# A change to a kernel

A Trainium2 kernel in raw Bass. Each change is traced through the code before it is run; then its result is given, and at the end why.

## The inputs

From the reference program:

~~~python
D_MODEL = 1024
BATCH = 1
SEQ = 512
DEPTH = 1
CHUNK = 64
Q_BLOCK = 128
EPS = 1e-6
SB_HEADS = 8
SB_HEAD_DIM = 64
SB_WIDTH = SB_HEADS * SB_HEAD_DIM
MLA_HEADS = 8
MLA_NOPE_DIM = 64
MLA_ROPE_DIM = 32
MLA_V_DIM = 64
MLA_Q_LORA = 384
MLA_KV_LORA = 256
MLA_QK_DIM = MLA_NOPE_DIM + MLA_ROPE_DIM
MLA_WIDTH = MLA_HEADS * MLA_V_DIM
ROPE_THETA = 10000.0
N_BRANCH = 2
IN_SPLIT_SIZES = (SB_WIDTH, SB_WIDTH, SB_WIDTH, SB_WIDTH,
                  MLA_Q_LORA, MLA_KV_LORA, MLA_ROPE_DIM, MLA_WIDTH,
                  N_BRANCH * D_MODEL)
IN_COLS = sum(IN_SPLIT_SIZES)
DEPTH_2 = 2
N_MIXERS = 2
N_HEADS = 16
HEAD_DIM = D_MODEL // N_HEADS
CONV_WIDTH = 3
D_FF = 4 * D_MODEL
PLE_DIM = 256
N_ATTN = (DEPTH_2 + 1) // 2
N_CONV = DEPTH_2 // 2
RMS_EPS = 1e-6
NEG_INF = -1e30
_drawn_inputs = setup_inputs
def setup_inputs(seed=0):
    out = dict(first_inputs(seed))
    for name, value in second_inputs(seed + 1).items():
        if name != "x":
            out[name + "_2"] = value
    return out
def setup_inputs(seed=0):
    import zlib
    import numpy as np
    out = dict(_drawn_inputs(seed))
    spreads = {}
    factors = {'norm_in_g': 8.0, 'b_gate': 5.283, 'q_norm_g': 8.0, 'kv_norm_g': 8.0, 'norm_f_g': 4.138}
    for name, (base, spread) in spreads.items():
        noise = np.random.default_rng([zlib.crc32(name.encode()), seed]).standard_normal(out[name].shape)
        drawn = base * np.exp(spread * noise) if base else spread * noise
        out[name] = __import__('jax').numpy.asarray(drawn.astype(out[name].dtype))
    for name, factor in factors.items():
        out[name] = (out[name] * factor).astype(out[name].dtype)
    return out
~~~

## The kernel

This version passes the check below. Parts that the changes do not touch are left out, as marked.

~~~python
from contextlib import ExitStack
import concourse.bass as bass
import numpy as np
from concourse import mybir
F32 = mybir.dt.float32
F32R = mybir.dt.float32r
BF16 = mybir.dt.bfloat16
ALU = mybir.AluOpType
ACT = mybir.ActivationFunctionType
AX = mybir.AxisListType.X
P = 128
S = 512
D = 1024
KT = D // P
# ... lines 15 to 42 left out
    cols, width = const_offsets()
# ... lines 44 to 58 left out
    half = ROPE // 2
# ... lines 60 to 87 left out
        self.first = {}
# ... lines 89 to 105 left out
class Place:
    def __init__(self, tab, name, j, i=0, per=0, passes=1, ahead=0):
        assert per % 2 == 0
        self.tab, self.i, self.per, self.passes = tab, i, per, passes
        self.at = tab.first[name] + j + ahead
        self.slot = self.at % 2
        self.exists = self.at < tab.count
        self.u = self.at + per * i
    def column(self, column, v):
        step = 0
        if self.passes > 1 and self.per:
            step = column[v + self.per] - column[v]
            assert all(column[v + self.per * n] == column[v] + step * n for n in range(self.passes))
        return column[v] + step * self.i
    @property
    def landed(self):
        return self.column(self.tab.landed, self.at)
    @property
    def tile(self):
        return self.column(self.tab.tile, self.at)
    @property
    def bank(self):
        assert self.passes == 1 or not self.per or (self.tab.tile[self.at + self.per] - self.tab.tile[self.at]) % 4 == 0
        return self.tab.tile[self.at] % 4
    @property
    def freed(self):
        if self.at < 2:
            return None
        return self.tab.end[self.at - 2] if self.passes == 1 else self.column(self.tab.tile, self.at - 1)
# ... lines 135 to 137 left out
    def add(self, name, k=1):
        self.n[name] = self.n.get(name, 0) + k
        return self.n[name]
    def __getitem__(self, name):
        return self.n.get(name, 0)
def hybrid_block_kernel(nc, ins, out):
    tab = UnitTable()
    ccols, cwidth = const_offsets()
    ctx = ExitStack()
    with ctx:
        def sb(name, shape, dt=F32):
            return ctx.enter_context(nc.sbuf_tensor(name, shape, dt))
        def sem(name):
            return ctx.enter_context(nc.semaphore(name))
        raw = sb("raw_weights", [P, 2, UNIT])
        wsp = sb("split_weights", [P, 2, 2, UNIT], F32R)
        act_a = sb("act_a", [P, 2, KT, S], F32R)
# ... lines 155 to 167 left out
        tmp = sb("tmp", [P, 4, S])
        sq = sb("sq", [P, 2, S])
        ssum = sb("ssum", [P, S])
        rstd = sb("rstd", [P, S])
# ... lines 172 to 177 left out
        banks = [ctx.enter_context(nc.psum_tensor(f"bank{i}", [P, S], F32)) for i in range(8)]
        x_stash = nc.dram_tensor("x_stash", [P, KT * S], F32, kind="Internal").ap()
        ident = consts[:, ccols["ident"]]
        ones = consts[:, ccols["ones"]]
# ... lines 182 to 188 left out
        def wt(i):
            return work[:, bass.ds(i * S, S)]
# ... lines 191 to 200 left out
        w_split = sem("w_split")
# ... lines 202 to 206 left out
        tile_done = sem("tile_done")
        tile_read = sem("tile_read")
# ... lines 209 to 212 left out
        sq_done = sem("sq_done")
        sq_added = sem("sq_added")
        stat_done = sem("stat_done")
# ... lines 216 to 223 left out
        gate_out = sem("gate_out")
        gated = sem("gated")
# ... lines 226 to 244 left out
        forget_log = sem("forget_log")
        p_landed = sem("p_landed")
        proj_landed = sem("proj_landed")
        proj_hi = sem("proj_hi")
        proj_split = sem("proj_split")
        p_split = sem("p_split")
        p_ready = sem("p_ready")
        conv_y = sem("conv_y")
# ... lines 253 to 258 stand in the diff
        out_saved = sem("out_saved")
        ATT = {}
        STICK_ONLY = ("clipped", "softplus", "masked", "rows_added", "part_hi", "part_ready", "summed", "w_exp")
        SOFTMAX_ONLY = ("turned", "negmax", "pt_hi", "pt_ready", "w_begun", "v_hi", "v_staged", "sum_log", "sum_inverse",
                        "gated")
        for kind in ("sb", "mla", "fox"):
            ATT[kind] = {n: sem(f"{kind}_{n}") for n in (
                "stage_hi", "staged", "scores", "exp", "normed", "out", "gathered", "o_hi", "o_ready")
                + (STICK_ONLY if kind == "sb" else SOFTMAX_ONLY)}
# ... lines 268 to 274 left out
        conv_in = by_k(ins["w_conv_in_2"][0])
# ... lines 276 to 363 left out
        TOKENS = (slice(0, S // 2), slice(S // 2, S))
        OUT_PIECES = [(a, slice(0, D)) for a in range(3)] + [(3, slice(a, b)) for a, b in ((0, 512), (512, 768), (768, D))]
        LAST_SQUARE = 0
# ... lines 367 to 390 left out
        def _(sp):
            def load(pl, dst, src, first=True):
                if first and pl.at >= 2:
                    sp.wait_ge(w_split, pl.u - 1)
# ... lines 395 to 437 left out
            with sp.Fori(1, 2) as i:
                for j in range(2):
                    pl = Place(tab, "sb_qk", j, i, 2, 2)
                    sp.wait_ge(w_split, pl.u - 1)
# ... lines 442 to 519 left out
            def embed_gate(layer):
                gate = by_k(ins["w_ple_gate_2"][layer])
# ... lines 522 to 590 left out
            for piece, (a, cols) in enumerate(OUT_PIECES):
                sp.wait_ge(out_tile, piece + 1)
# ... lines 593 to 595 left out
        def _(pe):
            n = Steps()
            def weights(pl, hl, a, b):
                return wsp[:, pl.slot, hl, a:b]
            def bank(pl, m):
                return banks[(pl.bank + m) % 4]
            def empty(tile, m=0):
                if not isinstance(tile, int) or tile + m >= 4:
                    pe.wait_ge(tile_read, tile + m - 3)
            def three(dst, w, a, first, last, done=None):
                nc.tensor.matmul(dst, w[0], a[0], start=first, stop=False)
                nc.tensor.matmul(dst, w[0], a[1], start=False, stop=False)
                mm = nc.tensor.matmul(dst, w[1], a[0], start=False, stop=last)
                if done is not None:
                    mm.then_inc(done, 1)
            def unit(pl, k_tiles, width, m_tiles, x, ready=None, by_tile=False, start=0, whole=None, first_m=0):
                pe.wait_ge(w_split, pl.u + 1)
                end = whole or k_tiles
                order = [(k, m) for k in range(start, k_tiles) for m in range(first_m, m_tiles)]
                if by_tile:
                    order.sort(key=lambda km: km[1])
                for k, m in order:
                    if ready and m == 0:
                        pe.wait_ge(ready[0], ready[1] + k + 1)
                    if k == 0:
                        empty(pl.tile, m)
                    c = k * width + m * P
                    three(bank(pl, m)[:, :], [weights(pl, hl, c, c + P) for hl in (0, 1)],
                          [x(hl, k) for hl in (0, 1)], k == 0, k == end - 1, tile_done if k == end - 1 else None)
            def opening_units(name, ready, between):
                a, b = (Place(tab, name, u) for u in (0, 1))
                halves = n.add("halves", len(HALVED[name]))
                for part, (pl, half) in enumerate(((a, 0), (b, 0), (a, 1), (b, 1))):
                    if part == 1:
                        pe.wait_ge(half_split, halves)
                    elif half:
                        pe.wait_ge(w_split, pl.u + 1)
# ... lines 633 to 646 left out
            def first_units(name, ready):
# ... lines 648 to 650 left out
                for u, k in FIRST_UNITS:
# ... lines 652 to 656 left out
                    if k == (KT // 2 if u in halved else 0):
                        pe.wait_ge(w_split, pl.u + 1)
# ... lines 659 to 664 left out
            def beside(pl, share, read=None, ready=None, dst=banks[6:]):
                if share == 0:
                    pe.wait_ge(w_split, pl.u + 1)
                    pe.wait_ge(tile_read, pl.tile if read is None else read)
# ... lines 669 to 675 left out
            def unit_tokens(pl, k_tiles, x, cols, rhs):
                pe.wait_ge(w_split, pl.u + 1)
# ... lines 678 to 683 left out
            def from_a(hl, k):
# ... lines 685 to 689 left out
            def project(name, passes, x, ready=None, first=0):
                with pe.Fori(first, passes) as i:
                    for j in range(2):
                        unit(Place(tab, name, j, i, 2, passes), KT, 256, 2, x, ready if j == 0 else None, by_tile=j == 1)
# ... lines 694 to 696 left out
            def statistics(tiles):
                sum_over_features(tiles, tiles).then_inc(stat_done, 1)
# ... lines 699 to 701 left out
            def end_statistics():
                pe.wait_ge(sq_done, n["squares"])
                nc.tensor.matmul(banks[7][:, :], ones, sq[:, (n["squares"] - 1) % 2, :], start=False, stop=True)\
                    .then_inc(stat_done, 1)
                n.add("stat")
# ... lines 707 to 709 left out
            def sum_over_features(tiles, summed):
                pe.wait_ge(sq_added, n.add("sq", summed))
                if n["stat"]:
                    pe.wait_ge(rstd_ready, n["stat"])
                if n["turned"]:
                    pe.wait_ge(rstd_tok_ready, n["turned"])
                n.add("squares", tiles)
                return nc.tensor.matmul(banks[7][:, :], ones, ssum[:, :], start=True, stop=summed == tiles)
            def turn_rstd():
                pe.wait_ge(rstd_ready, n["stat"])
                for a in range(TT):
                    mm = nc.tensor.matmul(banks[7][:, a:a + 1], rstd[0:1, a * P:(a + 1) * P], ones[0:1, 0:1],
                                          start=a == 0, stop=a == TT - 1)
                mm.then_inc(rstd_turned, 1)
# ... lines 724 to 731 left out
            nc.tensor.transpose(first_bank(tile)[:, 0:8], vec_raw[0:8, 2, :], ident[0:8, 0:8]).then_inc(tile_done, 1)
            def turn_x(tiles):
                for k in tiles:
# ... lines 735 to 739 left out
                    tr.then_inc(tile_done, 1)
            def turn_between(part, k):
# ... lines 742 to 749 left out
                elif part == 2 and k == KT // 2:
# ... lines 751 to 753 left out
                    nc.tensor.transpose(first_bank(tile + 1 + KT)[:, 120:149], vec_raw[0:29, 1, :], ident[0:29, 0:29])\
                        .then_inc(tile_done, 1)
# ... lines 756 to 767 left out
            with pe.Fori(0, SB_HEADS // 2) as i:
                for hh in range(2):
# ... lines 770 to 773 left out
                    for kt in reversed(range(TT)):
                        c = min(kt * P, S - 2 * P)
                        for part in (2, 3):
                            mm = nc.tensor.matmul(banks[kt][:, c:S], qk(part)[:, kt * P:(kt + 1) * P], qk(0)[:, c:S],
                                                  start=part == 2, stop=part == 3)
                        mm.then_inc(A["scores"], 1)
# ... lines 780 to 809 left out
            pe.wait_ge(w_split, pl.u + 1)
# ... lines 811 to 824 left out
            pe.wait_ge(w_split, pl.u + 1)
# ... lines 826 to 837 left out
            def softmax_attention(kind, heads):
# ... lines 839 to 893 left out
                def beside_values(pl, share):
                    if share == 0:
                        pe.wait_ge(w_split, pl.u + 1)
# ... lines 897 to 934 left out
            def mixer_out(name, layer, x, ready):
                def turn_p():
                    pe.wait_ge(p_landed, 16 * (layer + 1))
                    for k in range(2):
# ... lines 939 to 942 left out
                        tr.then_inc(tile_done, 1)
                if layer == 0:
                    begun = sum(w == "g" for w, _ in steps(PE_LAST))
                    a, b = (Place(tab, name, j) for j in range(2))
                    b_banks = [bank(b, m) for m in range(2)]
# ... lines 948 to 960 left out
            def embed_project(following, layer):
# ... lines 962 to 964 left out
                for m in range(4):
                    empty(tile, m)
                    for k in range(2):
                        if (m, k) == (0, 1):
                            begin_statistics()
                            end_statistics()
                        c = k * 512 + m * P
                        three(banks[(tile + m) % 4][:, :], [projection(hl)[:, c:c + P] for hl in (0, 1)],
                              [head_qk[:, 2 * hl + k, :] for hl in (0, 1)], k == 0, k == 1, tile_done if k == 1 else None)
            def mlp(layer):
# ... lines 975 to 978 left out
                def chunk(i, first=False, last=False):
                    if first:
                        first_units(name, base)
                    for j in range(2 if first else 0, 8):
                        pl = Place(tab, name, j, i, 8, chunks)
                        if j < 4:
                            unit(pl, KT, 256, 2, from_a)
                        else:
                            unit(pl, KT, 256, 2, from_b, (hid_ready, hid + KT * i) if j == 4 else None,
                                 by_tile=last and j == 7)
                chunk(0, first=True)
                with pe.Fori(1, chunks - 1) as i:
                    chunk(i)
                chunk(chunks - 1, last=True)
            def embed_gate(layer):
# ... lines 994 to 1003 stand in the diff
                addends = iter(range(KT))
                def turn_x(tiles):
                    for _ in range(tiles):
                        turn_out(X + next(x_tiles))
                def turn_addend(tiles):
                    for _ in range(tiles):
                        k = next(addends)
                        pe.wait_ge(gained, k + 1)
                        turn_out(EG + k)
                pl = Place(tab, "ple_gate1", 2)
                turn_x(3)
                unit(pl, KT // 2, 256, 2, from_a, whole=KT)
                turn_x(3)
                unit(pl, KT, 256, 2, from_a, start=KT // 2)
# ... lines 1018 to 1020 left out
                unit(pl, KT, 256, 1, from_a)
# ... lines 1022 to 1027 left out
                done = n.add("squares", KT)
                for half in range(2):
                    pe.wait_ge(gained, KT + half)
                    turn_out(EG + KT - 1, half)
                    if half == 0:
                        pe.wait_ge(sq_added, n.add("sq", KT - 2))
                        pe.wait_ge(rstd_ready, n["stat"])
                        pe.wait_ge(sq_done, done)
                        token_sums(0, (0, 1, 2), pl)
                        token_sums(1, (0, 1), pl)
# ... lines 1038 to 1043 stand in the diff
                    if k == 0:
                        empty(pl.tile, 1 + half)
                    c = k * 256 + P
                    three(dst[:, TOKENS[half]], [weights(pl, hl, c, c + P) for hl in (0, 1)],
                          [act_a[:, hl, k, TOKENS[half]] for hl in (0, 1)], k == 0, k == KT - 1,
                          tile_done if k == KT - 1 else None)
            def turn_out(at, half=None):
                t = n.add("turned_out") - 1
                if t >= 3:
                    pe.wait_ge(out_taken, t - 2)
                for a in range(TT) if half is None else (2 * half, 2 * half + 1):
                    tr = nc.tensor.transpose(banks[4 + t % 3][:, a * P:(a + 1) * P], wt(at)[:, a * P:(a + 1) * P], ident)
                tr.then_inc(out_turned, 1)
            def token_sums(half, parts, pl):
                at = token_sums_at(pl, half)
                for part in parts:
                    squares = (ssum[:, :], sq[:, 1 - LAST_SQUARE, :], sq[:, LAST_SQUARE, :])[part]
                    for a in (2 * half, 2 * half + 1):
                        mm = nc.tensor.matmul(at[:, a:a + 1], squares[:, a * P:(a + 1) * P], ones[:, 0:1],
                                              start=part == 0 and a == 2 * half, stop=part == 2 and a == 2 * half + 1)
                if part == 2:
                    mm.then_inc(stat_done, 1)
            mixer_out("fox_out", 0, from_a, (ATT["fox"]["o_ready"], 0))
            mlp(0)
            embed_gate(0)
            first_units("conv_in", n.add("in", KT) - KT)
            for j in range(2, 12):
                unit(Place(tab, "conv_in", j), KT, 256, 2, from_a)
# ... lines 1072 to 1075 left out
        def _(act):
# ... lines 1077 to 1079 left out
            def split(pl):
# ... lines 1081 to 1083 left out
                if pl.freed is not None:
                    act.wait_ge(tile_done, pl.freed)
                nc.scalar.activation(wsp[:, pl.slot, 0, :], raw[:, pl.slot, :], ACT.Copy)\
                    .then_inc(w_hi, 1)
            def split_share(pl, share, begun):
                if share == 0:
                    act.wait_ge(raw_landed[pl.slot], pl.landed)
                    act.wait_ge(tile_done, pl.freed)
                cols = slice(share * UNIT // 2, (share + 1) * UNIT // 2)
                nc.scalar.activation(wsp[:, pl.slot, 0, cols], raw[:, pl.slot, cols], ACT.Copy)\
                    .then_inc(w_hi if share else begun, 1)
            def split_half(name, j, half):
                pl = Place(tab, name, j)
                cols = slice(half * UNIT // 2, (half + 1) * UNIT // 2)
                if name == "sb_qk" and half == 0:
# ... lines 1099 to 1105 stand in the diff
            def ahead(name, j, i=0, per=0, passes=1):
                split(Place(tab, name, j, i, per, passes, ahead=1))
            def square(src, k, parity):
                if not isinstance(k, int) or k >= 2:
                    act.wait_ge(sq_added, n["added"] + k - 1)
                nc.scalar.activation(sq[:, parity, :], src, ACT.Square).then_inc(sq_done, 1)
            def squared(tiles, last=False):
                n.add("added", tiles - last)
                n.add("squares", tiles)
            def norm_input(gain, order, following=None, meanwhile=None):
                base, x0 = n["in"], n["x"]
                for what, k in steps(order):
                    if what == "h":
                        act.wait_ge(x_ready, x0 + k + 1)
                        nc.scalar.activation(act_a[:, 0, k, :], wt(X + k), ACT.Copy, scale=col(gain + k))\
                            .then_inc(in_hi, 1)
                    elif what == "q":
                        square(wt(X + k), k, (n["squares"] + k) % 2)
                    elif what == "v":
                        split_half(following, k, 0)
                    elif what == "w":
                        if k in HALVED[following]:
                            split_half(following, k, 1)
# ... lines 1129 to 1133 left out
            def first_input():
                for what, k in steps(FIRST_ORDER):
                    if what == "h":
                        act.wait_ge(tile_done, 1 + k + 1)
                        act.wait_ge(tile_read, 1)
                        nc.scalar.activation(act_a[:, 0, k, :], first_bank(1 + k)[:, :], ACT.Copy, scale=col(G_IN + k))\
# ... lines 1140 to 1143 left out
                    elif what == "u":
                        act.wait_ge(quarter_landed[k], 16)
                        cols = slice(k * UNIT // 4, (k + 1) * UNIT // 4)
                        nc.scalar.activation(wsp[:, 0, 0, cols], raw[:, 0, cols], ACT.Copy).then_inc(quarter_hi, 1)
                    else:
                        split_half("sb_qk", k, "vw".index(what))
                n.add("in", KT)
                squared(KT)
            def make_rstd(dst, width):
                act.wait_ge(stat_done, n.add("stat"))
                nc.scalar.activation(dst, banks[7][:, :], ACT.Ln, bias=eps[:, :], scale=1.0 / width).then_inc(ln_done, 1)
                act.wait_ge(ln_done, n["stat"])
# ... lines 1156 to 1168 left out
                        square(wt(tiles_at + k), k, (n["squares"] + k) % 2)
# ... lines 1170 to 1206 left out
            for j in range(2):
# ... lines 1208 to 1212 left out
                for m in range(2):
# ... lines 1214 to 1216 left out
                    nc.scalar.activation(tmp[:, m, :], wt(TILES["sb"]["gate"] + 2 * j + m), ACT.Sigmoid).then_inc(gate_out, 1)
# ... lines 1218 to 1259 left out
            def output_hi(kind, k):
                if kind == "mla":
                    act.wait_ge(ATT[kind]["gated"], k + 1)
# ... lines 1263 to 1288 left out
            for m in range(4):
                nc.scalar.activation(wt(11 + m), wt(TILES["mla"]["gate"] + m), ACT.Sigmoid).then_inc(gate_out, 1)
# ... lines 1291 to 1300 left out
            for m in range(TT + MLA_HEADS):
                act.wait_ge(tile_done, pl.tile + m + 1)
                bank = banks[(pl.bank + m) % 4]
# ... lines 1304 to 1372 left out
            for k in range(KT):
# ... lines 1374 to 1376 left out
                nc.scalar.activation(act_a[:, 0, k, :], wt(Y_SB + k), ACT.Copy).then_inc(merged_hi, 1)
# ... lines 1378 to 1398 left out
            def split_projection(following):
                f = FILLERS.index(following)
                act.wait_ge(proj_landed, 16 * (f + 1))
                if f:
                    act.wait_ge(tile_done, tab.extra[FILLERS[f - 1]] + 4)
                nc.scalar.activation(projection(0), projection_raw(following), ACT.Copy).then_inc(proj_hi, 1)
            def embed_out(following, j, m):
                tile = tab.extra[following] + m
                act.wait_ge(tile_done, tile + 1)
# ... lines 1408 to 1416 left out
            def mlp(layer):
                chunks = D_FF // D
                name = f"mlp{layer}"
                def chunk(i, first=False, last=False):
                    for j in range(8):
# ... lines 1422 to 1428 left out
                        for m in range(2):
                            if j < 4:
                                pl = Place(tab, name, j, i, 8, chunks)
                                act.wait_ge(tile_read, pl.tile + m + 1)
                                nc.scalar.activation(act_b[:, 0, 2 * j + m, :], tmp[:, m, :], ACT.Square)\
                                    .then_inc(hid_hi, 1)
                            elif last:
# ... lines 1436 to 1438 left out
                                square(wt(16 + k), k, (n["squares"] + k) % 2)
# ... lines 1440 to 1444 left out
                split_half(f"ple_gate{layer}", 1, 0)
                make_rstd(banks[7][:, :], D)
                norm_input(G_NORM2 + 48 * layer + 32, HI_ORDER, following=f"ple_gate{layer}",
                           meanwhile=lambda m: embed_out(f"ple_gate{layer}", 1, m))
            def take_out(k, at, half=None):
                t = n.add("turned_out") - 1
                act.wait_ge(out_turned, t + 1)
                tiles = slice(0, TT) if half is None else slice(2 * half, 2 * half + 2)
# ... lines 1453 to 1455 left out
            def embed_gate(layer):
                name = f"ple_gate{layer}"
                for j in range(4):
                    if j == 0:
                        ahead(name, 1)
                        make_rstd(rstd[:, :], D)
# ... lines 1462 to 1466 left out
                        for k in range(3, 6):
                            take_out(k, OUT_X)
                    def sigmoid(m):
                        act.wait_ge(tile_read, pl.tile + m + 1)
                        nc.scalar.activation(tmp[:, 2 + m, :], tmp[:, m, :], ACT.Sigmoid).then_inc(gate_out, 1)
                    def square_gated(m):
                        act.wait_ge(gated, n.add("gated"))
                        k = 2 * j + m
                        square(wt(k), k, (n["squares"] + k) % 2)
                    def sigmoid_half(half):
                        act.wait_ge(tile_read, pl.tile + 2 + half)
                        nc.scalar.activation(tmp[:, 3, TOKENS[half]], tmp[:, 1, TOKENS[half]], ACT.Sigmoid).then_inc(gate_out, 1)
                    assert (n["squares"] + KT - 1) % 2 == LAST_SQUARE or layer == 0
                    def square_half(half):
                        act.wait_ge(gated, n.add("gated"))
                        act.wait_ge(sq_added, n["added"] + KT - 2)
                        nc.scalar.activation(sq[:, LAST_SQUARE, TOKENS[half]], wt(KT - 1)[:, TOKENS[half]], ACT.Square).then_inc(sq_done, 1)
                    def token_rstd(pl, half):
                        tiles = slice(2 * half, 2 * half + 2)
                        act.wait_ge(stat_done, n.add("stat"))
                        nc.scalar.activation(rstd_tok[:, tiles], token_sums_at(pl, half)[:, tiles], ACT.Ln, bias=eps[:, :],
                                             scale=1.0 / D).then_inc(ln_done, 1)
# ... lines 1489 to 1499 stand in the diff
                        for k in range(1, 3):
                            take_out(k, OUT_E)
                        square_gated(0)
                        take_out(3, OUT_E)
                        sigmoid_half(0)
                        take_out(4, OUT_E)
                        square_half(0)
                        take_out(5, OUT_E)
                        take_out(6, OUT_E)
# ... lines 1509 to 1514 left out
                        return
                    for m in range(2):
                        sigmoid(m)
                    for m in range(2):
                        square_gated(m)
                    if layer == 1:
                        for k in ((), (0, 1, 2), (6, 7))[j]:
                            take_out(k, OUT_X)
# ... lines 1523 to 1529 stand in the diff
            embed_gate(0)
            norm_input(G_NORM2 + 48, HI_ORDER, following="conv_in")
            for j in range(12):
                if j == 0:
                    ahead("conv_in", 1)
                    make_rstd(rstd[:, :], D)
                elif j > 1:
                    ahead("conv_in", j)
# ... lines 1538 to 1546 left out
        def _(dve):
# ... lines 1548 to 1552 left out
            def split(pl):
# ... lines 1554 to 1556 left out
                V.tensor_tensor(wsp[:, pl.slot, 1, :], raw[:, pl.slot, :], wsp[:, pl.slot, 0, :].bitcast(F32),
                                ALU.subtract).then_inc(w_split, 1)
            def split_share(pl, share, begun):
# ... lines 1560 to 1563 left out
                cols = slice(share * UNIT // 4, (share + 1) * UNIT // 4)
                lo = V.tensor_tensor(wsp[:, pl.slot, 1, cols], raw[:, pl.slot, cols], wsp[:, pl.slot, 0, cols].bitcast(F32),
                                     ALU.subtract)
                if share == 3:
                    lo.then_inc(w_split, 1)
            def split_half(name, j, half):
                pl = Place(tab, name, j)
                cols = slice(half * UNIT // 2, (half + 1) * UNIT // 2)
                dve.wait_ge(*((w_hi, pl.u + 1) if half else (half_hi, n.add("halves"))))
                V.tensor_tensor(wsp[:, pl.slot, 1, cols], raw[:, pl.slot, cols], wsp[:, pl.slot, 0, cols].bitcast(F32),
                                ALU.subtract).then_inc(w_split if half else half_split, 1)
            def ahead(name, j, i=0, per=0, passes=1):
                split(Place(tab, name, j, i, per, passes, ahead=1))
            def third_after_norm(name):
                dve.wait_ge(w_split, Place(tab, name, 1).u + 1)
                ahead(name, 1)
            def done(pl, m=0):
                dve.wait_ge(tile_done, pl.tile + m + 1)
                return banks[(pl.bank + m) % 4]
            def scaled(dst, pl, m=0):
                V.tensor_tensor(dst, done(pl, m)[:, :], rstd[:, :], ALU.mult).then_inc(tile_read, 1)
            def wait_rstd(k=1):
                dve.wait_ge(rstd_ready, n.add("stat", k))
# ... lines 1587 to 1595 left out
            def add_normed(tiles_at, gain, next_gain, following):
                wait_rstd()
                def scale(k):
                    V.scalar_tensor_tensor(out=banks[SCALED + k % 2][:, :], in0=wt(tiles_at + k), scalar=col(gain + k),
                                           in1=banks[7][:, :], op0=ALU.mult, op1=ALU.mult).then_inc(out_scaled, 1)
                def add(k):
                    dve.wait_ge(out_scaled, n["scaled"] + k + 1)
                    V.tensor_tensor(wt(X + k), banks[SCALED + k % 2][:, :], wt(X + k), ALU.add).then_inc(x_ready, 1)
# ... lines 1604 to 1613 left out
            def project(name, passes, tiles_at, factor=True, first=0):
                with dve.Fori(first, passes) as i:
                    for j in range(2):
                        ahead(name, j, i, 2, passes)
                        pl = Place(tab, name, j, i, 2, passes)
                        for m in range(2):
                            dst = wt(tiles_at + 4 * i + 2 * j + m)
                            if factor:
                                scaled(dst, pl, m)
                            else:
                                V.tensor_copy(dst, done(pl, m)[:, :]).then_inc(tile_read, 1)
            def values_out(name, j, at, width, i=0, per=0, passes=1):
                pl = Place(tab, name, j, i, per, passes)
                ahead(name, j, i, per, passes)
                for a in range(TT):
                    c = at * S + a * width + 256 * j
                    V.tensor_scalar(work[:, bass.ds(c + 256 * per * i, 256)], done(pl, a)[:, 0:256],
                                    rstd_tok[:, a:a + 1], None, ALU.mult).then_inc(tile_read, 1)
# ... lines 1632 to 1641 left out
            dve.wait_ge(tile_done, tile + 1)
# ... lines 1643 to 1657 left out
            dve.wait_ge(tile_done, tile + KT + 1)
# ... lines 1659 to 1680 left out
            def silu(at, sigmoid):
                dve.wait_ge(gate_out, n.add("gate"))
                V.tensor_tensor(wt(at), wt(at), sigmoid, ALU.mult).then_inc(silu_done, 1)
# ... lines 1684 to 1722 left out
            def beside_out(dst, pl, m):
                dve.wait_ge(tile_done, pl.tile + m + 1)
                V.tensor_tensor(dst, banks[6 + m][:, :], rstd[:, :], ALU.mult).then_inc(tile_read, 1)
            def gather(kind, i, hh):
# ... lines 1727 to 1730 left out
                if kind != "sb":
                    dve.wait_ge(A["sum_inverse"], 2 * i + hh + 1)
                    V.tensor_tensor(dst, src, sum_inverse(hh), ALU.mult).then_inc(A["gathered"], 1)
                    if kind == "mla" and hh == 1:
                        dve.wait_ge(A["gathered"], FREE + 2 * i + 2)
                        V.tensor_tensor(output_tile(kind, i), output_tile(kind, i), wt(TILES[kind]["gate"] + i), ALU.mult)\
                            .then_inc(A["gated"], 1)
                else:
                    V.tensor_tensor(dst, src, wt(TILES[kind]["gate"] + i)[rows, :], ALU.mult).then_inc(A["gathered"], 1)
# ... lines 1740 to 1798 left out
            V.tensor_tensor(tmp[64:96, 2, :], done(pl, 1)[0:32, :], rstd[0:32, :], ALU.mult).then_inc(tile_read, 1)
            def gated_output(j):
                pl = Place(tab, "o_sb", j)
                for m in range(4):
                    k = 4 * j + m
                    dve.wait_ge(branch_gate, k + 1)
                    V.tensor_tensor(wt(Y_SB + k), done(pl, m)[:, :], wt(Y_GATE0 + k), ALU.mult).then_inc(tile_read, 1)
            def normed_latents(tiles, factor):
                wait_rstd()
                for k in tiles:
                    c = wt(LATENTS[k])
                    V.scalar_tensor_tensor(out=c, in0=c, scalar=col((G_Q if k < 3 else G_KV - 3) + k), in1=factor,
                                           op0=ALU.mult, op1=ALU.mult).then_inc(c_normed, 1)
# ... lines 1812 to 1819 left out
            V.tensor_tensor(tmp[64:96, 3, :], tmp[96:128, 2, :], rope[96:128, :], ALU.mult).then_inc(dve_step, 1)
            V.tensor_tensor(tmp[64:96, 2, :], tmp[64:96, 2, :], rope[64:96, :], ALU.mult).then_inc(dve_step, 1)
# ... lines 1822 to 1831 left out
            for j in range(2):
# ... lines 1833 to 1835 left out
                for m in range(4):
                    dst = wt(TILES["mla"]["q"] + 4 * j + m)
                    bank, part = done(pl, m), tmp[64:96, m % 2, :]
                    V.tensor_tensor(dst[0:96, :], bank[0:96, :], rope[0:96, :], ALU.mult).then_inc(q_scaled, 1)
                    if 4 * j + m > 1:
                        dve.wait_ge(q_rotated, 4 * j + m - 1)
                    V.tensor_tensor(part, bank[96:128, :], rope[96:128, :], ALU.mult).then_inc(tile_read, 1)
                    if j == 1 and m == 0:
                        ahead("q_up", 1)
            def softmax_attention(kind, heads):
# ... lines 1846 to 1862 left out
                def values_beside_out(here, m):
                    dve.wait_ge(tile_done, here.tile + m + 1)
# ... lines 1865 to 1913 left out
            for j in range(2):
                pl = Place(tab, "o_mla", j)
                ahead("o_mla", j)
                for m in range(4):
                    k = 4 * j + m
                    dve.wait_ge(branch_gate, KT + k + 1)
                    V.tensor_tensor(wt(Y_GATE1 + k), done(pl, m)[:, :], wt(Y_GATE1 + k), ALU.mult).then_inc(tile_read, 1)
# ... lines 1921 to 1925 left out
            with dve.Fori(0, 2) as i:
                for j in range(2):
                    ahead("w_out", j, i, 2, 2)
                    pl = Place(tab, "w_out", j, i, 2, 2)
                    for m in range(2):
                        x = wt(X + 4 * i + 2 * j + m)
                        V.tensor_tensor(x, done(pl, m)[:, :], x, ALU.add).then_inc(tile_read, 1)
# ... lines 1933 to 1936 left out
            for what, k in steps(FINAL_ORDER):
                if what == "m":
                    V.scalar_tensor_tensor(out=wt(X + k), in0=wt(X + k), scalar=col(G_F + k), in1=banks[7][:, :],
                                           op0=ALU.mult, op1=ALU.mult).then_inc(x_ready, 1)
# ... lines 1941 to 1953 left out
            dve.wait_ge(tile_done, tile + 1)
            V.tensor_tensor(f, banks[tile % 4][0:FOX_HEADS, :], rstd[0:FOX_HEADS, :], ALU.mult).then_inc(tile_read, 1)
            dve.wait_ge(tile_read, tile + 1)
            chain(V.tensor_scalar(f, f, b_forget[:, :], None, ALU.add))
            V.tensor_scalar(t, f, -1.0, SOFTPLUS_LINEAR, ALU.mult, ALU.min).then_inc(decay_done, 1)
# ... lines 1959 to 1981 left out
            def mixer_end(name, layer):
                tile = tab.extra[name]
                for k in range(2):
                    dve.wait_ge(tile_done, tile + k + 1)
# ... lines 1986 to 1990 left out
                for j in range(4):
# ... lines 1992 to 1996 left out
                    for m in range(2):
                        if layer == 0 and j == 0:
                            dve.wait_ge(tile_done, pl.tile + m + 1)
# ... lines 2000 to 2005 left out
            def mlp(layer):
# ... lines 2007 to 2009 left out
                def chunk(i, first=False, last=False):
                    for j in range(8):
                        if last and j == 5:
                            split_projection(f"ple_gate{layer}")
# ... lines 2014 to 2020 left out
                        if j < 4:
                            h = hid + KT * i + 2 * j
                            for m in range(2):
                                V.scalar_tensor_tensor(out=tmp[:, m, :], in0=done(pl, m)[:, :], scalar=0.0,
                                                       in1=rstd[:, :], op0=ALU.max, op1=ALU.mult).then_inc(tile_read, 1)
                            for m in range(2):
                                dve.wait_ge(tile_read, pl.tile + m + 1)
                                V.tensor_tensor(tmp[:, 2 + m, :], tmp[:, m, :], tmp[:, m, :], ALU.mult)\
# ... lines 2029 to 2034 left out
                        else:
                            for m in range(2):
                                t = wt(16 + 2 * (j - 4) + m)
                                if first:
                                    V.tensor_copy(t, done(pl, m)[:, :]).then_inc(tile_read, 1)
                                else:
                                    V.tensor_tensor(t, done(pl, m)[:, :], t, ALU.add).then_inc(tile_read, 1)
# ... lines 2042 to 2046 left out
                split_half(f"ple_gate{layer}", 1, 0)
                add_normed(16, G_NORM2 + 48 * layer + 24, G_NORM2 + 48 * layer + 32, f"ple_gate{layer}")
            def embed_gate(layer):
                name = f"ple_gate{layer}"
                for j in range(4):
                    pl = Place(tab, name, j)
                    if j == 0:
                        third_after_norm(name)
                        wait_rstd()
# ... lines 2056 to 2061 stand in the diff
                    for m in range(2):
                        if late and m and layer == 1:
# ... lines 2064 to 2070 stand in the diff
                        if layer == 1:
# ... lines 2072 to 2079 stand in the diff
                    cols = TOKENS[half]
                    V.tensor_tensor(tmp[:, 1, cols], done(pl, 1 + half)[:, cols], rstd[:, cols], ALU.mult).then_inc(tile_read, 1)
                def gated_half(half):
                    cols = TOKENS[half]
                    dve.wait_ge(gate_out, n.add("gate"))
                    V.tensor_tensor(wt(k)[:, cols], wt(k)[:, cols], tmp[:, 3, cols], ALU.mult).then_inc(gated, 1)
                    dve.wait_ge(gated, 2 * KT + half)
                    if half:
                        V.tensor_tensor(sq[:, LAST_SQUARE, cols], wt(k)[:, cols], wt(k)[:, cols], ALU.mult).then_inc(sq_done, 1)
                    V.tensor_scalar(wt(EG + k)[:, cols], wt(k)[:, cols], col(G_NORM2 + 48 + 40 + k), None, ALU.mult)\
                        .then_inc(gained, 1)
                def out_rows(a, cols):
                    x, e = (token_major(at)[:, a, cols] for at in (OUT_X, OUT_E))
                    V.scalar_tensor_tensor(out=x, in0=e, scalar=rstd_tok[:, a:a + 1], in1=x, op0=ALU.mult, op1=ALU.add)\
                        .then_inc(out_tile, 1)
                scaled_half(0)
                gated_half(0)
                scaled_half(1)
                gated_half(1)
# ... lines 2099 to 2111 left out
            for j in range(12):
                pl = Place(tab, "conv_in", j)
                if j == 0:
                    third_after_norm("conv_in")
                    wait_rstd()
                elif j > 1:
                    ahead("conv_in", j)
                part, pair = j % 3, j // 3
                if part == 0:
                    for m in range(2):
                        scaled(wt(m), pl, m)
                elif part == 1:
                    for m in range(2):
                        scaled(tmp[:, m, :], pl, m)
                    dve.wait_ge(tile_read, pl.tile + 2)
                    for m in range(2):
                        V.tensor_tensor(padded[m][:, 2:S + 2], tmp[:, m, :], wt(m), ALU.mult).then_inc(dve_step, 1)
# ... lines 2129 to 2144 left out
                else:
# ... lines 2146 to 2148 left out
                    for m in range(2):
                        V.tensor_tensor(tmp[:, 2 + m, :], tmp[:, 2 + m, :], tmp[:, m, :], ALU.mult).then_inc(conv_y, 1)
# ... lines 2151 to 2159 left out
        def _(pool):
            n = Steps()
            def sum_squares(tiles, last=0):
                if n["stat"]:
                    pool.wait_ge(stat_done, n["stat"])
                n.add("stat")
                done = n.add("squares", tiles) - tiles
                added = n.add("added", tiles - last) - (tiles - last)
                def add(k, parity):
                    pool.wait_ge(sq_done, done + k + 1)
                    nc.gpsimd.tensor_tensor(ssum[:, :], ssum[:, :], sq[:, parity, :], ALU.add).then_inc(sq_added, 1)
                    pool.wait_ge(sq_added, added + k + 1)
                pool.wait_ge(sq_done, done + 2)
                nc.gpsimd.tensor_tensor(ssum[:, :], sq[:, 0, :], sq[:, 1, :], ALU.add).then_inc(sq_added, 2)
                pool.wait_ge(sq_added, added + 2)
# ... lines 2175 to 2183 left out
            with pool.Fori(0, SB_HEADS // 2) as i:
                for hh in range(2):
                    h = 2 * i + hh
                    for r in range(TT):
# ... lines 2188 to 2190 left out
                        nc.gpsimd.tensor_tensor(diagonal, diagonal, strict, ALU.mult).then_inc(A["masked"], 1)
# ... lines 2192 to 2232 left out
~~~

## The check

Each version is built for the chip and then run in the instruction-level simulator with its race detector on. The run must end, and the outputs must be finite and agree with the reference within bounds. A version can fail by a data race, a semaphore race, a deadlock, NaN or inf, wrong values, a read of memory that it has not written, or a refusal by the build. The simulator fills memory that was never written with NaN and refuses most reads of bytes that still belong to an earlier tile.

## Change 1, to the kernel above

~~~diff
--- before.py
+++ after.py
@@ -253,6 +253,12 @@
         conv_hi = sem("conv_hi")
         conv_ready = sem("conv_ready")
         gained = sem("gained")
+        gate_used = sem("gate_used")
+        half_tile = sem("half_tile")
+        half_scaled = sem("half_scaled")
+        half_sigmoid = sem("half_sigmoid")
+        half_gated = sem("half_gated")
+        half_square = sem("half_square")
         out_turned = sem("out_turned")
         out_taken = sem("out_taken")
         out_tile = sem("out_tile")
@@ -994,10 +1000,11 @@
                 embed_project(f"ple_gate{layer}", layer)
                 first_units(f"ple_gate{layer}", n.add("in", KT) - KT)
                 if layer == 0:
-                    project(f"ple_gate{layer}", 2, from_a, first=1)
+                    unit(Place(tab, "ple_gate0", 2), KT, 256, 2, from_a)
+                    gate_in_halves(Place(tab, "ple_gate0", 3))
                     begin_statistics()
                     keep_array_busy(S)
-                    end_statistics()
+                    end_in_halves()
                     keep_array_busy(S, S, S, S, S)
                     return
                 x_tiles = iter(range(KT))
@@ -1038,6 +1045,35 @@
                     else:
                         pe.wait_ge(sq_done, done + 1)
                         token_sums(1, (2,), pl)
+            def gate_in_halves(pl):
+                pe.wait_ge(w_split, pl.u + 1)
+                def piece(k, m, b, cols, done=None):
+                    c = k * 256 + m * P
+                    three(bank(pl, b)[:, cols], [weights(pl, hl, c, c + P) for hl in (0, 1)],
+                          [act_a[:, hl, k, cols] for hl in (0, 1)], k == 0, k == KT - 1, done)
+                for k in range(KT - 2):
+                    if k == 0:
+                        empty(pl.tile, 0)
+                    piece(k, 0, 0, slice(0, S))
+                    for half in range(2):
+                        if k == 0:
+                            empty(pl.tile, 1 + half)
+                        piece(k, 1, 1 + half, TOKENS[half], gate_used if (k, half) == (KT // 2 - 1, 1) else None)
+                for k in range(KT - 2, KT):
+                    piece(k, 0, 0, slice(0, S), tile_done if k == KT - 1 else None)
+                for half in range(2):
+                    for k in range(KT - 2, KT):
+                        piece(k, 1, 1 + half, TOKENS[half], (tile_done if half else half_tile) if k == KT - 1 else None)
+            def end_in_halves():
+                squares = sq[:, (n["squares"] - 1) % 2, :]
+                for half in range(2):
+                    if half:
+                        pe.wait_ge(sq_done, n["squares"])
+                    else:
+                        pe.wait_ge(half_square, 1)
+                    mm = nc.tensor.matmul(banks[7][:, TOKENS[half]], ones, squares[:, TOKENS[half]], start=False, stop=half == 1)
+                mm.then_inc(stat_done, 1)
+                n.add("stat")
             def tokens_half(pl, half, k_tiles):
                 dst = bank(pl, 1 + half)
                 for k in k_tiles:
@@ -1099,7 +1135,9 @@
                     act.wait_ge(half_landed, 16)
                 else:
                     act.wait_ge(raw_landed[pl.slot], pl.landed)
-                if pl.freed is not None:
+                if name == "conv_in" and half == 0:
+                    act.wait_ge(gate_used, 1)
+                elif pl.freed is not None:
                     act.wait_ge(tile_done, pl.freed)
                 nc.scalar.activation(wsp[:, pl.slot, 0, cols], raw[:, pl.slot, cols], ACT.Copy)\
                     .then_inc(w_hi if half else half_hi, 1)
@@ -1489,11 +1527,19 @@
                         act.wait_ge(ln_done, n["stat"])
                         nc.scalar.activation(rstd_tok[:, tiles], rstd_tok[:, tiles], ACT.Exp, scale=-0.5).then_inc(rstd_ready, 1)
                     if layer == 0 and j == 3:
+                        split_half("conv_in", 1, 0)
                         sigmoid(0)
                         square_gated(0)
-                        sigmoid(1)
-                        square_gated(1)
+                        act.wait_ge(half_scaled, 1)
+                        nc.scalar.activation(tmp[:, 3, TOKENS[0]], tmp[:, 1, TOKENS[0]], ACT.Sigmoid).then_inc(half_sigmoid, 1)
+                        act.wait_ge(tile_read, pl.tile + 2)
+                        nc.scalar.activation(tmp[:, 3, TOKENS[1]], tmp[:, 1, TOKENS[1]], ACT.Sigmoid).then_inc(gate_out, 1)
+                        act.wait_ge(half_gated, 1)
+                        act.wait_ge(sq_added, n["added"] + KT - 2)
+                        nc.scalar.activation(sq[:, (n["squares"] + KT - 1) % 2, TOKENS[0]], wt(KT - 1)[:, TOKENS[0]], ACT.Square)\
+                            .then_inc(half_square, 1)
                         table("natural_log_exp_and_others")
+                        n.add("gated")
                         break
                     if layer == 1 and j == 3:
                         sigmoid(0)
@@ -1523,7 +1569,6 @@
                         if j == 2:
                             take_out(0, OUT_E)
                 squared(KT, last=True)
-                split_half("conv_in", 1, 0)
                 make_rstd(banks[7][:, :], D)
             mixer_end("fox_out", 0)
             mlp(0)
@@ -2056,6 +2101,8 @@
                     elif j > 1:
                         ahead(name, j)
                     late = j == 3
+                    if late and layer == 0:
+                        split_half("conv_in", 1, 0)
                     scaled(tmp[:, 0, :], pl, 0)
                     if not late:
                         scaled(tmp[:, 1, :], pl, 1)
@@ -2064,7 +2111,8 @@
                             last_halves(pl)
                             return
                         if late and m:
-                            scaled(tmp[:, 1, :], pl, 1)
+                            gate_halves(pl)
+                            break
                         dve.wait_ge(gate_out, n.add("gate"))
                         k = 2 * j + m
                         V.tensor_tensor(wt(k), wt(k), tmp[:, 2 + m, :], ALU.mult).then_inc(gated, 1)
@@ -2072,8 +2120,33 @@
                             dve.wait_ge(gated, KT + k + 1)
                             V.tensor_scalar(wt(EG + k), wt(k), col(G_NORM2 + 48 + 40 + k), None, ALU.mult).then_inc(gained, 1)
                 dve.wait_ge(gated, KT * (layer + 1))
-                split_half("conv_in", 1, 0)
                 add_normed(0, G_NORM2 + 40, G_NORM2 + 48, "conv_in")
+            def gate_halves(pl):
+                k = KT - 1
+                def scaled_half(half):
+                    cols = TOKENS[half]
+                    if half:
+                        dve.wait_ge(tile_done, pl.tile + 2)
+                    else:
+                        dve.wait_ge(half_tile, 1)
+                    V.tensor_tensor(tmp[:, 1, cols], banks[(pl.bank + 1 + half) % 4][:, cols], rstd[:, cols], ALU.mult)\
+                        .then_inc(tile_read if half else half_scaled, 1)
+                def gated_half(half):
+                    cols = TOKENS[half]
+                    if half:
+                        dve.wait_ge(gate_out, n.add("gate"))
+                    else:
+                        dve.wait_ge(half_sigmoid, 1)
+                    V.tensor_tensor(wt(k)[:, cols], wt(k)[:, cols], tmp[:, 3, cols], ALU.mult)\
+                        .then_inc(gated if half else half_gated, 1)
+                scaled_half(0)
+                scaled_half(1)
+                gated_half(0)
+                gated_half(1)
+                dve.wait_ge(gated, KT)
+                dve.wait_ge(half_square, 1)
+                V.tensor_tensor(sq[:, 1 - LAST_SQUARE, TOKENS[1]], wt(k)[:, TOKENS[1]], wt(k)[:, TOKENS[1]], ALU.mult)\
+                    .then_inc(sq_done, 1)
             def last_halves(pl):
                 k = KT - 1
                 def scaled_half(half):
~~~

### Trace

1. The hunks, in order.
 - Six semaphores are added: `gate_used`, `half_tile`, `half_scaled`, `half_sigmoid`, `half_gated`, `half_square`.
 - PE, layer 0: `project(..., first=1)` becomes `unit(2)` plus `gate_in_halves(3)`; `end_statistics` becomes `end_in_halves`.
 - `gate_in_halves` writes banks `pl.bank`, +1 and +2; `end_in_halves` writes bank 7 by token halves from `sq`.
 - ACT `split_half`: half 0 of `conv_in` waits `gate_used` instead of `tile_done`.
 - ACT layer 0, j = 3: the conv_in half split comes earlier; the second tile's sigmoid is halved; only tokens 0:256 of tile 7 are squared, into `sq[:, (n["squares"] + KT - 1) % 2]`. The old later split goes.
 - DVE: an earlier split, and `gate_halves`, which squares tokens 256:512 into `sq[:, 1 - LAST_SQUARE]`.

2. Weight slot. conv_in unit 1 takes the slot two places back, gate unit 3. With KT = 8 and width 256, a unit is 2048 columns, so half 0 is columns 0:1024, which are k = 0..3. `gate_used` rises on `(KT // 2 - 1, 1)`, that is k = 3, m = 1, second half, last of its three matmuls. The Trainium skill's TensorE page says matmuls start and complete in program order, so every read of those columns is over. If conv_in unit 0 is also halved, its old slot user is unit 2, which PE issues before unit 3, so the same wait covers it.

3. Can the earlier split lock? ACT and DVE hold at j = 3 until PE reaches unit 3, k = 3. PE needs `empty(pl.tile, 0)`, `empty(pl.tile, 1)` and `empty(pl.tile, 2)`, the last being `tile_read >= pl.tile - 1`. That asks for unit 2's first tile, which DVE reads at j = 2, ahead of the hold. Unit 3's weights are likewise split earlier by `ahead`. DVE's wait on `half_hi` follows ACT's matching activation, so the order is acyclic.

4. Banks. Unit 3 has two counted tiles but fills three banks. Bank +2 last held tile `pl.tile - 2`, released by the count `pl.tile - 1`: correct. The next counted tile, `pl.tile + 2`, also maps to bank +2, and its own `empty` asks only for `pl.tile - 1`. Could conv_in overwrite half 1 before DVE reads it? conv_in's matmuls need `in` inputs, made from `x_ready` in `add_normed`, which depends on statistics that wait on DVE's last square. `scaled_half(1)` increments `tile_read` to `pl.tile + 2`, ACT waits for that before its second sigmoid, and the chain continues through `gate_out`, `gated`, `sq_done`, `stat_done`. The bank is read first.

5. Accumulation flags. Each token half has its own bank, so `start` at k = 0 in one does not clear the other. In bank 7, `begin_statistics` opens the full 512 columns and both half matmuls add with `start=False` on disjoint columns. The bits are set there, so both add.

6. Counts on tile 7. DVE order: `scaled_half(0)` raises `half_scaled`; `scaled_half(1)` raises `tile_read`; `gated_half(0)` waits `half_sigmoid`; `gated_half(1)` waits `gate_out`. ACT order: `half_scaled`, sigmoid 0, `tile_read >= pl.tile + 2`, sigmoid 1, `half_gated`, square. No cycle. `gated` reaches 8 from half 1. Half 0 of `wt(7)` reaches later DVE reads through `half_gated` → ACT → `half_square`. `n.add("gated")` keeps ACT's count at 8. `sq_done` gets seven from ACT and one from DVE, the eighth gated by `half_square`, so Pool's earlier waits cannot be met by it.

7. `tmp`. `scaled_half(0)` overwrites `tmp[:, 1]`, last read by ACT's sigmoid at j = 2, whose `gate_out` DVE has already taken. `tmp[:, 3]` is rewritten by ACT after `square_gated` waited for DVE's j = 2 product. Both are ordered.

8. Which `sq` buffer holds tile 7? ACT uses `(n["squares"] + 7) % 2` and PE reads `(n["squares"] - 1) % 2` after adding 8, so these two agree. DVE uses the constant `1 - LAST_SQUARE` = 1. For layer 1 the code asserts `(n["squares"] + KT - 1) % 2 == LAST_SQUARE`, which is 0, so the count there is odd; the five latent tiles fit that. Between the layer 0 gate and the layer 1 gate, the printed advance is `squared(KT, last=True)`, and the other norms are over D = 1024, eight tiles each. Multiples of eight keep the parity, so at layer 0 the count is odd as well and ACT's tile 7 goes to buffer 0. The assertion's `or layer == 0` hints at the other parity but does not establish it; some norm counters stand in omitted lines.

9. Consequence with buffer 0 for tile 7. Tile 6 is then in buffer 1. ACT's half square waits `sq_added >= n["added"] + 6`, which frees tile 5 (buffer 0) only. DVE waits `half_square` and then writes buffer 1, tokens 256:512. Pool's add of tile 6 reads `sq[:, 1]` and ends at `added + 7`; DVE waits for no such value. The write and Pool's read are unordered: a data race. PE would also read stale squares of tile 5 in buffer 0, tokens 256:512, giving a wrong sum of squares.

10. Remaining operands: the SBUF×PSUM products on DVE have one PSUM input each, and the 256-column slices are aligned and within one bank. They are legal.

11. Ranking. Banks, slots and counts close. The hard-coded `1 - LAST_SQUARE` is the open place: by the parity of eight-tile norms it names tile 6's buffer, and the first failure met would be the race with Pool's add, ahead of the wrong statistics. The unseen counters leave real room for a pass if layer 0 has the other parity.

Verdict before the run: it fails with a data race (chance of passing: 45 in 100).

### Result

The version failed with a data race.

~~~text
RaceCondition: Single-core race (core 0)
WRITE(sq) without proper synchronization with prior op READ(sq) which is Pool instruction #108, but this WRITE is only synchronized with Pool instructions through #107.
Prior Instruction I-14301 :  PL TensorTensor wait:S[sq_done]>=68 out=[dt.float32@ssum_set:[[512, 128], [1, 512]]] in=[dt.float32@ssum_set:[[512, 128], [1, 512]], dt.float32@sq_set+512:[[1024, 128], [1, 512]]] op=AluOpType.add  update:S[sq_added]++1
Current Instruction I-13251 : DVE TensorTensor wait:S[half_square]>=1 out=[dt.float32@sq_set+768:[[1024, 128], [1, 256]]] in=[dt.float32@work_set+3840:[[16384, 128], [1, 256]], dt.float32@work_set+3840:[[16384, 128], [1, 256]]] op=AluOpType.mult  update:S[sq_done]++1
~~~

## Trying a fix

Steps 8 and 9 found this. `sq_set+768` is buffer 1, tokens 256:512. Pool #108, waiting `sq_done` >= 68, adds tile 6, so the base is 61 and tile 7 uses buffer (61 + 7) % 2 = 0. Naming `LAST_SQUARE` supplies the buffer freed by `sq_added` and read by PE.

~~~diff
--- before.py
+++ after.py
@@ -2146,5 +2146,5 @@
                 dve.wait_ge(gated, KT)
                 dve.wait_ge(half_square, 1)
-                V.tensor_tensor(sq[:, 1 - LAST_SQUARE, TOKENS[1]], wt(k)[:, TOKENS[1]], wt(k)[:, TOKENS[1]], ALU.mult)\
+                V.tensor_tensor(sq[:, LAST_SQUARE, TOKENS[1]], wt(k)[:, TOKENS[1]], wt(k)[:, TOKENS[1]], ALU.mult)\
                     .then_inc(sq_done, 1)
             def last_halves(pl):
~~~

DVE's write moves to buffer 0. Its last Pool reader is the tile 5 add, #107, already ordered through ACT's `sq_added` wait and `half_square`. ACT and DVE fill disjoint halves, and PE with 69 squares reads (69 - 1) % 2 = 0, so both halves belong to tile 7. No count changes. The remaining risk is a fault hidden behind the first, such as in `keep_array_busy` or the early weight split, whose neighbours are left out; the printed chains there close. Chance of passing: 88 in 100.

The patched version passed the check.

The run confirms that the index cures the fault: race and value checks pass, with the early split and the token halves kept. No overlap is given up and no wait is added. The patched version was not run on a chip. The printed `or layer == 0` still exempts layer 0 from the parity assertion, so `LAST_SQUARE` rests there on the count alone.

## Why change 1 failed

The rule that decides the case: a wait on `sq_added` that ends at one tile's add frees that tile's buffer, but not the neighbouring one, which holds the next tile until the next add has read it. It comes from the message and the printed waits; the Trainium skill's architecture page says that the engines run in parallel and meet only through semaphores. Before the change ACT alone squared the whole of tile 7, and `square(wt(k), k, (n["squares"] + k) % 2)` took buffer and wait from the same `k`.

A chip would be harmed: by the code, PE would sum buffer 0, whose tokens 256:512 the failing version leaves with tile 5's squares, whichever way the race falls (not run).

The trace in hindsight. The forecast of a data race was right, and step 9 decided it: the wait in front of the DVE write ends one add too early for buffer 1. Step 9's stale sum is a second effect of the same index; the patched version does not have it and its outputs agree with the reference. Step 8 left the parity open because "some norm counters stand in omitted lines"; the `sq_done` count in the message and the pass of the patched version now bear out its reading that the last square goes to buffer 0. Steps 8 and 9 hold.

To carry over. When a tile's write into an alternating buffer is shared between two engines, compute the buffer index for each writer and reader, and check that the wait in front of each write frees that buffer, and not only its neighbour.
